# A change to a kernel

A Trainium2 kernel in raw Bass. Each change is traced through the code before it is run; then its result is given, and at the end why.

## The inputs

From the reference program:

~~~python
D_MODEL = 1024
BATCH = 1
SEQ = 128
DEPTH = 2
DEC_BATCH = 1
DEC_SEQ = 256
PAST_LEN = 128
GRID_W = 64
N_MIXERS = 2
N_HYENA_LAYERS = (DEPTH + 1) // 2
N_ATTN_LAYERS = DEPTH // 2
SHORT_CONV = 3
FILTER_HIDDEN = 64
N_BANDS = 16
POS_EMB_DIM = 1 + 2 * N_BANDS
DECAY_TARGET = 1e-2
FAST_DECAY_PCT = 0.3
SLOW_DECAY_PCT = 1.5
N_HEADS = 16
HEAD_DIM = D_MODEL // N_HEADS
WIN_ROWS = 8
WIN_COLS = 16
Q_BLOCK = 128
N_GROUPS = 4
EXPERTS_PER_GROUP = 4
N_EXPERTS = N_GROUPS * EXPERTS_PER_GROUP
TOP_K = 2
D_EXPERT = 512
DEEPNORM_ALPHA = (2 * DEPTH) ** 0.25
DEEPNORM_BETA = (8 * DEPTH) ** -0.25
LN_EPS = 1e-5
kernel_name = 'hybrid_hyena_natten_hmoe_diffusion_step'
~~~

The reference program's inputs, by name, type and shape:

~~~text
x_prompt: float32 [1, 128, 1024]
x_sample: float32 [1, 256, 1024]
cache_k: float32 [1, 1, 16, 128, 64]
cache_v: float32 [1, 1, 16, 128, 64]
c: float32 [1, 1024]
c_ctx: float32 [1024]
w_ada: float32 [2, 1024, 6144]
b_ada: float32 [2, 6144]
ln_g: float32 [2, 2, 1024]
ln_b: float32 [2, 2, 1024]
hy_w_in: float32 [1, 1024, 3072]
hy_b_in: float32 [1, 3072]
hy_conv_w: float32 [1, 3, 3072]
hy_conv_b: float32 [1, 3072]
hy_f_w1: float32 [1, 33, 64]
hy_f_b1: float32 [1, 64]
hy_f_w2: float32 [1, 64, 64]
hy_f_b2: float32 [1, 64]
hy_f_w3: float32 [1, 64, 2048]
hy_f_freq: float32 [1, 64]
hy_decay: float32 [1, 2048]
hy_d: float32 [1, 1024]
hy_w_out: float32 [1, 1024, 1024]
hy_b_out: float32 [1, 1024]
na_w_qkv: float32 [1, 1024, 3072]
na_b_qkv: float32 [1, 3072]
na_rpb: float32 [1, 16, 15, 31]
na_w_out: float32 [1, 1024, 1024]
na_b_out: float32 [1, 1024]
moe_w_group: float32 [2, 1024, 4]
moe_b_group: float32 [2, 4]
moe_w_expert: float32 [2, 1024, 16]
moe_b_expert: float32 [2, 16]
moe_w_up: float32 [2, 16, 1024, 1024]
moe_w_down: float32 [2, 16, 512, 1024]
~~~

## The kernel

This version passes the check below. Parts that the changes do not touch are left out, as marked.

~~~python
import itertools
import math
from contextlib import ExitStack
import numpy as np
import concourse.bass as bass
from concourse import mybir
D = 1024
KT = D // 128
PROMPT, SAMPLE = 128, 256
TOK = PROMPT + SAMPLE
TT = TOK // 128
COND = [0, 1, 1]
# ... lines 13 to 27 left out
TOKENS_AT = [slice(1, 1 + PROMPT), *(slice(PROMPT + 2 + k, PROMPT + 2 + k + 255, 2) for k in range(2))]
NEG = -1.0e30
RING = 6
EXTRA = 5
ADA_W, IN_W, OUT_W, QKV_W = 12, 6, 2, 6
MOE_W = 3 * EXPERTS
COND_SEG = [("cond0", 0, 0), ("cond1", 0, 1), ("cond2", 0, 2), ("cond3", 0, 3), ("cond4", 0, 11),
            ("cond5", 1, 0), ("cond6", 1, 1), ("cond7", 1, 2), ("cond8", 1, 3)]
DOTS = [[4, 5, 6, 7, 8, 9, 10], [4, 5, 6, 7, 8, 9, 10, 11]]
# ... lines 37 to 44 stand in the diff
def place_weights():
    free, held, last, loads = list(range(RING)), [], {}, {}
    for name in LOAD_ORDER:
        n = PIECES.get(name, 1)
        W_AT[name] = len(W_SLOT)
        if name.startswith("moe"):
            turn = free + [RING + 1, RING + 2, RING, RING + 3, RING + 4]
# ... lines 52 to 67 left out
def ending(l):
    return [(f"out{l}_00", 1), (f"out{l}_01", 1), (f"out{l}_10", 1), (f"xf{l}_0", 2), (f"out{l}_11", 1), (f"logit{l}_0", 1), (f"tok{l}_0", 2),
            (f"out{l}_20", 1), (f"xf{l}_1", 2), (f"out{l}_21", 1), (f"logit{l}_1", 1), (f"tok{l}_1", 2),
            (f"gf{l}", 1), (f"xf{l}_2", 2), (f"logit{l}_2", 1), (f"tok{l}_2", 2), (f"rank{l}", 1)]
G_AT = {}
_at = 0
for _name, _n in [("mlp0", 1), ("decay0", 1), ("decay1", 1), ("mlp1", 1), ("decay2", 1), ("decay3", 1),
                  ("cond0", 1), ("filt0", 4), ("cond0_sum", 1), ("cond1", 1), ("filt1", 4), ("cond1_sum", 1),
                  ("cond2", 1), ("filt2", 4), ("cond2_sum", 1), ("cond3", 1), ("cond3_sum", 1), ("xm0", 8),
                  *[p for s in range(IN_W) for p in ((f"in_{s}", 4), *([(f"filtK{q}", 4) for q in range(3)] if s == 0 else []))
                    if s < 5],
# ... lines 79 to 93 stand in the diff
V_ADA, V_CC, V_CS, V_BQK = 0, 96, 104, 112
V_BIN, V_CW, V_CB = 128, 152, 224
V_LNG, V_LNB = 248, 280
V_COLS = 312
MLP_W1, MLP_W2, MLP_COL = TOK, TOK + FH, TOK + 3 * FH
MLP_COLS = MLP_COL + 3
DFT_COLS = 2048
# ... lines 101 to 111 left out
def shape_constants():
# ... lines 113 to 125 left out
    for L in (PROMPT, SAMPLE):
        pos = np.arange(L, dtype=np.float32)[by_parity if L == SAMPLE else slice(None), None]
# ... lines 128 to 147 left out
def side_by_side(A, feat, cols):
    vectors = np.concatenate([A[n].reshape(-1, 128) for n in ("b_ada", "c_ctx", "c")]
                             + [A["na_b_qkv"][0, 0:2 * D].reshape(-1, 128)]
                             + [A[n].reshape(-1, 128) for n in ("hy_b_in", "hy_conv_w", "hy_conv_b", "ln_g", "ln_b")])
    first = np.concatenate([vectors.T, np.eye(128, dtype=np.float32), cols], axis=1)
# ... lines 153 to 157 left out
    for i, n in enumerate(("hy_f_b1", "hy_f_b2", "hy_f_freq")):
# ... lines 159 to 161 left out
    return {"k_first": np.ascontiguousarray(first, np.float32), "k_mlp": mlp, "k_cond": np.ascontiguousarray(conds, np.float32), **rows}
# ... lines 163 to 174 left out
def build(nc, A, y_prompt, y_sample, new_k, new_v):
# ... lines 176 to 180 left out
    with ctx:
# ... lines 182 to 184 left out
        RA = RING * 16384
        RX0 = RA + 12288 + 12384
        RTOK = RX0 + 12384
        RK = RTOK + 12288
        RM = RK + 24576
# ... lines 190 to 193 left out
        hT = at("hT", [128, KT, TOK], RA)
# ... lines 195 to 214 left out
        tok = at("tok", [128, TT, D], RTOK)
# ... lines 216 to 241 left out
        bv = at("bv", [128, D], RM + 8192)
# ... lines 243 to 260 left out
        order_key, order_rank, order_at, base_new = (at(n, [128, EXPERTS], RM + 3520 + 64 * i)
                                                     for i, n in enumerate(("order_key", "order_rank", "order_at", "base_new")))
# ... lines 263 to 292 left out
        x = at("x", [128, TT, D], o); o += 12288
        gate = at("gate", [128, 2, D], o)
# ... lines 295 to 297 left out
        skip = at("skip", [128, D], o); o += 8192
        first = at("first", [128, V_COLS + 136], o); o += 4 * V_COLS + 544
        VT, ident, cols = first[:, 0:V_COLS], first[:, V_COLS:V_COLS + 128], first[:, V_COLS + 128:V_COLS + 136]
# ... lines 301 to 310 left out
        ps = [ctx.enter_context(nc.psum_tensor(f"bank{i}", [128, 512], f32)) for i in range(8)]
        def sem(name):
            return ctx.enter_context(nc.semaphore(name))
        w_loaded = [sem(f"w_loaded{r}") for r in range(RING + EXTRA)]
        expert_done = [sem(f"expert_done{l}") for l in range(DEPTH)]
        group_ready = sem("group_ready")
        evacuated = [sem(f"evacuated{b}") for b in range(8)]
        first_in, x_in, filt_in, rows_in, rows_moe_in, moe_in, att_in, dft_in, skip_in, skip_ready = (
            sem(n) for n in ("first_in", "x_in", "filt_in", "rows_in", "rows_moe_in", "moe_in", "att_in", "dft_in", "skip_in", "skip_ready"))
        scond_ready, mod_ready, scond_zero = sem("scond_ready"), sem("mod_ready"), sem("scond_zero")
        cond_sum_ready = sem("cond_sum_ready")
        sb_ready, dot_done = sem("sb_ready"), sem("dot_done")
        ones_ready, in0_half, row_ready = sem("ones_ready"), sem("in0_half"), sem("row_ready")
        rows_landed = sem("rows_landed")
        marg_ready, mh_ready, decay_ready, taps_ready = (
            sem(n) for n in ("marg_ready", "mh_ready", "decay_ready", "taps_ready"))
        tap_ready = sem("tap_ready")
        mlp_in, dabs_in, hdif_ready = sem("mlp_in"), sem("dabs_in"), sem("hdif_ready")
        tmp_ready, Y_moved = sem("tmp_ready"), sem("Y_moved")
        mirror_ready = [sem(f"mirror_ready{h}") for h in range(2)]
        product_ready, row_summed = sem("product_ready"), sem("row_summed")
        ftmp_ready, hsum_ready = sem("ftmp_ready"), sem("hsum_ready")
        guards_ready, z_ready, z_used, u_ready = (
            sem(n) for n in ("guards_ready", "z_ready", "z_used", "u_ready"))
        var_ready, sd_ready, mean_ready, norm_done, ln_done, dve_step = (
            sem(n) for n in ("var_ready", "sd_ready", "mean_ready", "norm_done", "ln_done", "dve_step"))
        ex_ready, ex_done, M_ready, nb_ready, idx_ready = (
            sem(n) for n in ("ex_ready", "ex_done", "M_ready", "nb_ready", "idx_ready"))
        s_ready, max_ready, p_ready, rden_ready, t_ready, pv_done, o_evac, bias_in, pad_ready = (
            sem(n) for n in ("s_ready", "max_ready", "p_ready", "rden_ready", "t_ready", "pv_done", "o_evac",
                             "bias_in", "pad_ready"))
# ... lines 342 to 348 stand in the diff
        y_out, prompt_scaled, prompt_done = sem("y_out"), sem("prompt_scaled"), sem("prompt_done")
        token_rows = [nc.dram_tensor(f"token_rows{l}", [4 * TOK, D // 4], f32).ap() for l in range(DEPTH)]
        moe_sems = []
        for l in range(DEPTH):
            moe_sems.append({n: sem(f"{n}{l}") for n in (
                "oh_pair", "oh_ready", "gathered", "picks_ready", "list_summed", "list_ready", "hot_ready", "picks_step", "rows_named", "rows_stored", "x_added", "rows0_in", "rows1_in", "xgT_ready", "up_ready", "sa_ready",
                "he_ready", "heT_ready", "y_ready", "y_step", "y3_ready", "oh_first_ready", "ohT_ready", "srow_ready", "combined")})
# ... lines 356 to 360 left out
        def bank_spans(t):
            if t < 2:
                return [(bank_at(t, o), slice(256 * o, 256 * o + 256)) for o in range(4)]
            return [(ps[6 + h][:, :], slice(512 * h, 512 * h + 512)) for h in range(2)]
        def w_view(i, k, n):
            return ring[W_SLOT[i]][:, :].rearrange("p (k n) -> p k n", k=k)
        def cond_rows(l):
            return ring[W_SLOT[W_AT[f"sb{l}"]]]
        def summand(q, c):
            return cond_rows(0)[:, 3 * D:4 * D] if c == 0 else w_view(W_AT["dot0_9"], 4, D)[:, q, :]
# ... lines 371 to 374 left out
        def wait_weights(eng, i):
            eng.wait_ge(w_loaded[W_SLOT[i]], 16 * W_COUNT[i])
        def wait_group(eng, g):
            eng.wait_ge(group_ready, g + 1)
        def wait_evacuated(eng, g):
            eng.wait_ge(evacuated[g % 8], g // 8 + 1)
        def wait_all_evacuated(eng, end):
            for g in range(end - 8, end):
                wait_evacuated(eng, g)
        @block.sync
        def _(sp):
            def last_group(j):
                for seg, _, _ in COND_SEG:
                    if j == W_AT[seg]:
                        return G_AT[seg]
                for l in range(DEPTH):
                    if 0 <= j - W_AT[f"out{l}"] < OUT_W:
                        return G_AT[f"out{l}_2{j - W_AT[f'out{l}']}"]
                for s in range(IN_W):
                    if j == W_AT[f"in_{s}"]:
# ... lines 395 to 401 stand in the diff
                    return
                for l in range(DEPTH):
                    m = W_AT[f"moe{l}"]
                    if m <= j < m + MOE_W:
                        sp.wait_ge(expert_done[l], (j - m) // 3 + 1)
                        return
                    if j == W_AT[f"sb{l}"]:
# ... lines 409 to 411 left out
                    for r, n in enumerate(DOTS[l]):
                        if j == W_AT[f"dot{l}_{n}"]:
# ... lines 414 to 418 left out
                sp.wait_ge(group_ready, last_group(j) + 1)
            def load(i, src, k):
                wait_slot_free(i)
                sp.dma_start(w_view(i, k, 4096 // k), src.rearrange("(k p) n -> p k n", p=128)
# ... lines 423 to 430 left out
            def experts(l):
                up, down = A["moe_w_up"][l], A["moe_w_down"][l]
                first = W_AT[f"moe{l}"]
                def piece(i, src):
                    sp.dma_start(w_view(i, 4, 1024), src.rearrange("o (k p) n -> p (o k) n", p=128)
                                 ).then_inc(w_loaded[W_SLOT[i]], 16)
                S = moe_sems[l]
                def wait_used(i):
                    e, c = divmod(i, 3)
# ... lines 440 to 444 left out
                for i in range(MOE_W):
                    e, c = divmod(i, 3)
# ... lines 447 to 450 left out
                    if e < FIRST:
                        who = slice(e, e + 1)
                    elif c == 0:
                        who = bass.ds(sp.value_load(NBi[0:1, NB_ID + e:NB_ID + e + 1], min_val=0, max_val=EXPERTS - 1), 1)
                    if i < RING:
                        wait_slot_free(first + i)
                    elif i == RING and l == 0:
                        for j in range(KT):
                            wait_evacuated(sp, G_AT["inv"] + j)
                    elif i == RING or i == RING + 1:
                        sp.wait_ge(group_ready, G_AT[f"out{l}_21"] + 1)
                        if l == 1:
                            sp.wait_ge(kv_out, 32)
                    elif i == RING + 2:
                        sp.wait_ge(group_ready, G_AT[f"tok{l}_2"] + 2)
                        sp.wait_ge(ln_done, TT * (2 * l + 1))
                    elif i == RING + 3:
                        sp.wait_ge(S["rows_stored"], 48)
                        sp.wait_ge(S["gathered"], 1)
                    elif i == RING + 4:
                        sp.wait_ge(S["x_added"], 1)
                    elif i >= RING + EXTRA:
                        wait_used(i - RING - EXTRA)
                    piece(first + i, up[who, c * 512:(c + 1) * 512, :] if c < 2 else down[who, :, :])
            def rows_after_experts(l):
                sp.wait_ge(expert_done[l], EXPERTS - 1)
                for src, r in ((A["ln_g"][l, 1], 1), (A["ln_b"][l, 1], 2)):
                    sp.dma_start(rows_moe[:, r, :], bass.AP(src.tensor, src.offset, [[0, 128], [1, D]])).then_inc(rows_moe_in, 16)
            def cond(k):
                seg, l, n = COND_SEG[k]
                load(W_AT[seg], A["w_ada"][l][:, n * 512:(n + 1) * 512], 8)
            def load_named(name):
# ... lines 483 to 485 left out
                elif name == "in_0":
                    i = W_AT[name]
                    wait_slot_free(i)
                    for b, landed in enumerate((in0_half, w_loaded[W_SLOT[i]])):
                        sp.dma_start(w_view(i, 8, 512)[:, 4 * b:4 * b + 4, :],
                                     A["hy_w_in"][0][512 * b:512 * b + 512, 0:512].rearrange("(k p) n -> p k n", p=128)).then_inc(landed, 16)
                elif kind == "in":
                    load(W_AT[name], A["hy_w_in"][0][:, int(n) * 512:(int(n) + 1) * 512], 8)
                elif kind == "qkv":
                    load(W_AT[name], A["na_w_qkv"][0][:, int(n) * 512:(int(n) + 1) * 512], 8)
                elif kind.startswith("dot"):
                    l = int(kind[3:])
                    r = 512 * (int(n) - DOTS[l][0])
                    load(W_AT[name], A[f"k_ada{l}"][r:r + 512, :], 4)
                else:
                    i = W_AT[name]
                    wait_slot_free(i)
                    sp.dma_start(ring[W_SLOT[i]][:, 0:2 * D], bass.AP(A["k_cond"].tensor, A["k_cond"].offset, [[0, 128], [1, 2 * D]])
                                 ).then_inc(w_loaded[W_SLOT[i]], 16)
            sp.dma_start(first[:], A["k_first"]).then_inc(first_in, 16)
            sp.dma_start(mlp[:], A["k_mlp"]).then_inc(mlp_in, 16)
            sp.dma_start(dabs[0:1, :], bass.AP(A["hy_decay"].tensor, A["hy_decay"].offset, [[0, 1], [1, 2 * D]])).then_inc(dabs_in, 16)
            for d in range(2):
                sp.dma_start(fw3[d * FH:(d + 1) * FH, :], A["hy_f_w3"][0][:, d * D:(d + 1) * D]).then_inc(filt_in, 16)
# ... lines 510 to 515 left out
            for name in LOAD_ORDER[LOAD_ORDER.index("in_0"):LOAD_ORDER.index("out0")]:
                load_named(name)
                if name == "in_0":
                    sp.dma_start(dft[:], A["k_dft"]).then_inc(dft_in, 16)
                    sp.wait_ge(group_ready, G_AT["decay3"] + 1)
                    sp.dma_start(skip[0:1, :], bass.AP(A["hy_d"].tensor, A["hy_d"].offset, [[D, 1], [1, D]])).then_inc(skip_in, 16)
            for s in range(OUT_W):
# ... lines 523 to 529 stand in the diff
                load(W_AT["out1"] + s, A["na_w_out"][0][:, s * 512:(s + 1) * 512], 8)
            experts(1)
            rows_after_experts(1)
            for h in range(2):
                hs = slice(h * 512, (h + 1) * 512)
                sp.wait_ge(ln_done, 3 * TT + 1 + h)
                sp.dma_start(y_sample[0, 128:256, hs], x[:, 2, hs]).then_inc(y_out, 16)
            for h in range(2):
                hs = slice(h * 512, (h + 1) * 512)
                sp.wait_ge(prompt_done, h + 1)
                sp.dma_start(y_prompt[0, :, hs], x[:, 0, hs]).then_inc(y_out, 16)
            for h in range(2):
                hs = slice(h * 512, (h + 1) * 512)
# ... lines 543 to 546 left out
        def _(pool):
            def row_to_all(dst, src, n):
                return pool.dma_start(dst, bass.AP(src.tensor, src.offset, [[0, 128], [1, n]]))
            for n in range(6):
                t, h = divmod(n, 2)
# ... lines 552 to 561 left out
            i = W_AT["dot0_9"]
            wait_weights(pool, i)
            pool.wait_ge(sb_ready, 1)
            for k in range(8):
                q, c = divmod(k, 2)
                if c == 0 and q > 0:
                    pool.wait_ge(row_summed, 2 * q - 1)
                nc.gpsimd.tensor_tensor(summand(q, c), w_view(i, 4, D)[:, q, :], cond_rows(0)[:, c * D:(c + 1) * D], ALU.mult
                                        ).then_inc(product_ready, 1)
            def mirrored(r):
                hs = slice(0, 512)
# ... lines 573 to 577 left out
            for n in range(5):
                h, q = divmod(n, 3)
                hs = slice(h * 512, (h + 1) * 512)
# ... lines 581 to 587 left out
            def load_rows(l, bias):
                row_to_all(rows[:, 0, :], bias, D).then_inc(rows_in, 16)
                row_to_all(rows[:, 1, :], A["ln_g"][l, 0], D).then_inc(rows_in, 16)
            def load_beta(l):
                row_to_all(row_beta[:], A["ln_b"][l, 0], D).then_inc(rows_in, 16)
            def moe_side(l):
# ... lines 594 to 596 left out
                row_to_all(br[:, 0:4], A["moe_b_group"][l], 4).then_inc(moe_in, 16)
                row_to_all(br[:, 4:20], A["moe_b_expert"][l], 16).then_inc(moe_in, 16)
# ... lines 599 to 604 left out
                for t in range(TT):
                    for h in range(2):
                        wait_evacuated(pool, G_AT[f"tok{l}_{t}"] + h)
                    pool.dma_start(token_rows[l][512 * t:512 * t + 512, :].rearrange("(p j) n -> p (j n)", j=4), tok[:, t, :]
# ... lines 609 to 636 left out
                load_group(1, slice(1, 2), 1)
                load_group(2, slice(2, 3), 0)
                pool.wait_ge(nb_ready, l + 1)
                pool.wait_ge(evacuated[G_AT[f"gf{l}"] % 8], G_AT[f"gf{l}"] // 8 + 1)
                total = pool.value_load(NBi[0:1, NB_ALL:NB_ALL + 1], min_val=EXPERTS, max_val=MAX_BLOCKS)
                with pool.Fori(0, total >> 1) as i:
                    for b in range(2):
                        pool.wait_ge(S["xgT_ready"], i * 2 + b + 2)
                        load_group(i * 2 + b + 3, bass.ds(i * 2 + b + 3, 1), 1 - b)
            pool.wait_ge(group_ready, G_AT["inv"] + KT)
# ... lines 647 to 657 stand in the diff
                n = 128 if u < PAIRS else 384
                pool.wait_ge(rden_ready, u + 1)
                p = P[:, u % 3, 0, 0:n]
                nc.gpsimd.tensor_scalar_mul(p, p, den[:, 2 * u:2 * u + 1]).then_inc(scaled[0], 1)
            pool.wait_ge(o_evac, 6)
            pool.wait_ge(kv_out, 32)
# ... lines 664 to 667 left out
            for h in range(2):
                hs = slice(h * 512, (h + 1) * 512)
# ... lines 670 to 674 left out
        def _(pe):
            def bank(g):
                if g >= 8:
                    wait_evacuated(pe, g - 8)
                return ps[bank_of(g)]
            def mm(out, lhsT, rhs, first=True, last=True):
                return nc.tensor.matmul(out, lhsT, rhs, start=first, stop=last)
            def cond_rows_of(k):
                name, l, n0 = COND_SEG[k]
                i = W_AT[name]
                out = bank(G_AT[name])
                wait_weights(pe, i)
                w = w_view(i, 8, 512)
                for j in range(KT):
                    q = slice(32 * (j % 4), 32 * (j % 4) + 32)
                    last = mm(out[q, :], scond[:, j, :], w[:, j, :], j < 4, j >= 4)
                last.then_inc(group_ready, 1)
            def cond_sum_of(k):
                name, l, n0 = COND_SEG[k]
                out = bank(G_AT[f"{name}_sum"])
                wait_evacuated(pe, G_AT[name])
                for f in range(4):
                    last = mm(out[:, 2 * f:2 * f + 2], arow_at[l][:, n0 % 2, f * 128:(f + 1) * 128], cond_sum[:])
                last.then_inc(group_ready, 1)
            def gates(name, l, first_col, conds=(0, 1)):
                for c in conds:
                    for h in range(2):
                        g = G_AT[name] + 2 * (c - conds[0]) + h
                        out = bank(g)
                        for j in range(4):
                            col = mod[l][:, first_col + 4 * h + j, c:c + 1]
                            last = mm(out[:, j * 128:(j + 1) * 128], col.to_broadcast([128, 128]), ident[:])
                        last.then_inc(group_ready, 1)
            def transpose_tiles(name, src, count):
                for j in range(count):
                    out = bank(G_AT[name] + j)
                    for t in range(TT):
                        last = nc.tensor.transpose(out[:, t * 128:(t + 1) * 128], src[:, t, j * 128:(j + 1) * 128], ident[:])
                    last.then_inc(group_ready, 1)
            def turn_tile(name, src, t):
                for h in range(2):
                    out = bank(G_AT[name] + h)
                    for j in range(4):
                        last = nc.tensor.transpose(out[:, j * 128:(j + 1) * 128], src(4 * h + j, t), ident[:])
                    last.then_inc(group_ready, 1)
            def x_block(j, t):
                return x[:, t, j * 128:(j + 1) * 128]
            def to_tokens(name, src):
                for t in range(TT):
                    for h in range(2):
                        out = bank(G_AT[name] + 2 * t + h)
                        for j in range(4):
                            last = nc.tensor.transpose(out[:, j * 128:(j + 1) * 128], src(4 * h + j, t), ident[:])
                        last.then_inc(group_ready, 1)
            pe.wait_ge(mlp_in, 16)
            mm(bank(G_AT["mlp0"])[0:FH, 0:TOK], fw1, feat).then_inc(group_ready, 1)
            pe.wait_ge(row_ready, 1)
            pe.wait_ge(ones_ready, 1)
            def spread_decay(c):
                mm(bank(G_AT[f"decay{c}"])[:, :], ones[:], dabs[0:1, 512 * c:512 * c + 512]).then_inc(group_ready, 1)
            def filter_taps(t):
                for h in range(2):
                    for d in range(2):
                        f = slice(d * FH, (d + 1) * FH)
                        mm(bank(G_AT[f"filt{t}"] + 2 * h + d)[:, :], mh2[f, t * 128:(t + 1) * 128],
                           fw3[f, h * 512:(h + 1) * 512]).then_inc(group_ready, 1)
# ... lines 741 to 743 left out
            mm(bank(G_AT["mlp1"])[:, 0:TOK], fw2, mh1[:]).then_inc(group_ready, 1)
# ... lines 745 to 761 left out
            def spectrum_into(out, q, h, cos_src, sin_src):
                cs = slice(h * 512, (h + 1) * 512)
                for r, src in enumerate((cos_src, sin_src)):
# ... lines 765 to 770 left out
                    last.then_inc(group_ready, 1)
            pe.wait_ge(x_in, 32)
            transpose_tiles("xm0", x, KT)
            for s in range(IN_W):
                i = W_AT[f"in_{s}"]
                w = w_view(i, 8, 512)
                if s == 0:
                    pe.wait_ge(in0_half, 16)
                    for k in range(KT):
# ... lines 780 to 782 left out
                        for f in range(4):
                            last = mm(bank(G_AT["in_0"] + f)[:, 0:TOK], w[:, k, f * 128:(f + 1) * 128], hT0[:, k, :], k == 0, k == KT - 1)
                            if k == KT - 1:
                                last.then_inc(group_ready, 1)
                else:
                    wait_weights(pe, i)
                for f in range(4 if s > 0 else 0):
# ... lines 790 to 792 left out
                    last.then_inc(group_ready, 1)
                if s == 0:
# ... lines 795 to 799 left out
                    for h in range(2):
                        cs = slice(h * 512, (h + 1) * 512)
                        for r, src in enumerate((hsum, hdif)):
                            for k in range(2):
                                mm(bank(G_AT[f"filtK{1 + h}"] + 2 * r + k)[:, :], (Cs, Ss)[r][:, k, 0:128], src[:, 1 + k, cs]
                                   ).then_inc(group_ready, 1)
# ... lines 806 to 824 left out
            def sample_back(j):
# ... lines 826 to 831 left out
                last.then_inc(group_ready, 1)
# ... lines 833 to 845 left out
            wait_all_evacuated(pe, G_AT["out0_00"])
            def project_out(l, src):
                def half(t, h):
# ... lines 849 to 854 left out
                    last.then_inc(group_ready, 1)
                def turn(t):
                    for h in range(2):
# ... lines 858 to 861 left out
                        last.then_inc(group_ready, 1)
                def logits(t):
# ... lines 864 to 868 left out
                    last.then_inc(group_ready, 1)
# ... lines 870 to 892 left out
                last.then_inc(group_ready, 1)
# ... lines 894 to 896 left out
            def moe(l):
# ... lines 898 to 901 left out
                wait_evacuated(pe, G_AT[f"tok{l}_1"] + 1)
# ... lines 903 to 915 left out
                last.then_inc(group_ready, 1)
                wait_all_evacuated(pe, G_AT[f"rank{l}"] + 1)
                first = W_AT[f"moe{l}"]
                def combine(done, end=False):
                    for r in range(TT):
                        if r == 2:
                            pe.wait_ge(S["combined"], done)
                        for term in range(3):
                            for o in range(4):
                                t = ((2, 0, 1), (0, 1, 2))[o % 2][r]
                                last = mm(bank_at(t, o), ohT[32 * o:32 * o + 32, t, :], y3[32 * o:32 * o + 32, term, :], False,
# ... lines 927 to 932 left out
                def expert(e, nb, base):
                    i0 = first + 3 * e
# ... lines 935 to 937 left out
                    wup = [w_view(i0 + c, 4, 1024) for c in range(2)]
                    wd = w_view(i0 + 2, 4, 1024)
                    groups = (0, nb) if e < EXPERTS - 1 else (0, whole_pairs(base + nb) - base)
                    with pe.Fori(*groups) as b:
                        w1 = base + b + 1
                        pe.wait_ge(S["xgT_ready"], w1)
                        for k in range(KT):
# ... lines 945 to 947 left out
                            for q in range(4):
                                last = mm(ps[0][32 * q:32 * q + 32, 0:256].rearrange("s (g n) -> s g n", n=32),
# ... lines 950 to 956 left out
                        for q in range(4):
                            for o in range(4):
                                last = mm(ps[1][32 * o:32 * o + 32, 0:256], heT[:, 32 * q:32 * q + 32],
                                          wd[:, q, 256 * o:256 * o + 256], q == 0, q == 3)
                        last.then_inc(S["y_ready"], 1)
                    mm(ps[0][0:2, 0:2], ident[:, 0:2], ident[:, 0:2]).then_inc(expert_done[l], 1)
                    return nb_next
                pe.wait_ge(S["oh_ready"], 1)
                for t in range(TT):
                    for j in range(4):
                        last = mm(ps[1][32 * j:32 * j + 32, 0:256], hot[:, t, :], tok[:, t, 256 * j:256 * j + 256], t == 0, t == TT - 1)
# ... lines 968 to 970 left out
                for k in range(2):
                    for t in range(TT):
                        last = mm(ps[6 + k][:, t * 128:(t + 1) * 128], idxf[:, k, t:t + 1].to_broadcast([128, 128]), ident[:])
# ... lines 974 to 978 left out
                for n in range(2 * TT):
                    for j in range(4):
                        mm(ps[1][32 * j:32 * j + 32, 256:256 + LIST], oh_tok[:, n // TT, n % TT, :], in_group[:, n, :],
                           n == 0, n == 2 * TT - 1)
                for c in range(2):
                    picks = [n for n in range(2 * TT) if COND[n % TT] == c]
                    at_ = 256 + LIST * (1 + c)
                    for n in picks:
                        for j in range(4):
                            last = mm(ps[1][32 * j:32 * j + 32, at_:at_ + LIST], oh2[:, n // TT, n % TT, :], in_weight[:, n, :],
# ... lines 989 to 992 left out
                for h in range(2):
                    last = mm(ps[6 + h][:, :], eye_alpha[:], x[:, 2, 512 * h:512 * h + 512], True, False)
# ... lines 995 to 1005 left out
                combine(total * 2 + 1, True).then_inc(acc_ready, 1)
# ... lines 1007 to 1009 left out
            cond_rows_of(8)
            cond_sum_of(7)
            cond_sum_of(8)
            for k in (7, 8):
                wait_evacuated(pe, G_AT[f"cond{k}_sum"])
            pe.wait_ge(norm_done, 2 * TT + 2)
# ... lines 1016 to 1044 stand in the diff
                    last = nc.tensor.transpose(out[:, j * 128:(j + 1) * 128], kT[:, 4 * h + j, 0:128], ident[:])
                last.then_inc(group_ready, 1)
            pe.wait_ge(mod_ready, 5)
# ... lines 1048 to 1054 stand in the diff
                if u >= 2:
                    pe.wait_ge(p_ready if u - 2 < PAIRS else max_ready, 2 * (u - 1))
                S = [ps[2 * (u % 2) + i] for i in range(2)]
                d = [slice(DH * i, DH * i + DH) for i in range(2)]
                q = [qT[d[i], j, t * 128:(t + 1) * 128] for i in range(2)]
                if t == 0:
                    for i in range(2):
                        last = mm(S[i][:, 0:PROMPT], q[i], kT[d[i], j, 0:PROMPT])
                else:
                    for i in range(2):
                        mm(S[i][:, 0:SAMPLE], q[i], kT[d[i], j, PROMPT:TOK])
                    for i in range(2):
                        last = mm(S[i][:, SAMPLE:SAMPLE + PAST], q[i], kctxT[d[i], j, :])
                last.then_inc(s_ready, 1)
            def flip(u):
# ... lines 1070 to 1074 left out
                for i in range(2):
                    for c in range(1 if u < PAIRS else 3):
                        cs = slice(c * 128, (c + 1) * 128)
                        last = nc.tensor.transpose(ps[4 + i][:, cs], P[:, u % 3, i, cs], ident[:])
                last.then_inc(t_ready, 1)
            def weigh(u):
                t, j = divmod(u, PAIRS)
# ... lines 1082 to 1086 left out
                values = [tok[:, 0, :]] if t == 0 else [tok[:, 1, :], tok[:, 2, :], vctx[:, :]]
                for c, val in enumerate(values):
                    for i in range(2):
                        hs = slice((2 * j + i) * DH, (2 * j + i + 1) * DH)
                        last = mm(ps[6 + quad % 2][DH * i:DH * i + DH, (u % 4) * 128:(u % 4 + 1) * 128], val[:, hs],
                                  PT[:, u % 2, i, c * 128:(c + 1) * 128], c == 0, c == len(values) - 1)
# ... lines 1093 to 1104 left out
        def _(act):
# ... lines 1106 to 1109 left out
            def cond_rows_copied(k):
# ... lines 1111 to 1113 left out
                nc.scalar.activation(arow_at[l][:, n0 % 2, :], ps[bank_of(g)][:, :], ACT.Copy).then_inc(evacuated[g % 8], 1)
            def cond_sum_copied(k):
# ... lines 1116 to 1118 left out
                nc.scalar.activation(mod[l][:, 4 * n0:4 * n0 + 4, :].rearrange("p f c -> p (f c)"), ps[bank_of(g)][:, 0:8],
                                     ACT.Copy).then_inc(evacuated[g % 8], 1)
# ... lines 1121 to 1139 left out
            def condition_rows(l):
                wait_weights(act, W_AT[f"sb{l}"])
                both = cond_rows(l)[:, 0:2 * D]
                nc.scalar.activation(both, both, ACT.Silu).then_inc(sb_ready, 1)
            def spectrum_copied(q, r, h, g):
                wait_group(act, g)
                nc.scalar.activation(K[:, q, r, h * 512:(h + 1) * 512], ps[bank_of(g)][:, :], ACT.Copy).then_inc(evacuated[g % 8], 1)
            def modulate_odd(name, l, shift, scale, dst=hT):
                for j in range(1, KT, 2):
# ... lines 1149 to 1153 left out
                    last.then_inc(evacuated[g % 8], 1)
# ... lines 1155 to 1174 left out
            for n in range(24):
# ... lines 1176 to 1182 left out
                last.then_inc(evacuated[g % 8], 1)
# ... lines 1184 to 1199 left out
            for n in range(6):
                g = G_AT["ut"] + n
                wait_group(act, g)
                nc.scalar.activation(tok[:, n // 2, (n % 2) * 512:(n % 2 + 1) * 512], ps[bank_of(g)][:, :], ACT.Copy
                                     ).then_inc(evacuated[g % 8], 1)
# ... lines 1205 to 1213 left out
            def center_tile(n, t):
                act.wait_ge(mean_ready, TT * n + t + 1)
                spans = [(x[:, t, hs], hs) for hs in (slice(0, 512), slice(512, 1024))] if n % 2 == 0 else bank_spans(t)
                for i, (src, cs) in enumerate(spans):
# ... lines 1218 to 1220 left out
            def modulate_upper(name, l, shift, scale, t):
# ... lines 1222 to 1224 left out
                for j in range(4):
                    last = nc.scalar.activation(hT[:, 4 + j, t * 128:(t + 1) * 128], ps[bank_of(g)][:, j * 128:(j + 1) * 128], ACT.Identity,
                                                bias=mod[l][:, shift + 4 + j, c:c + 1], scale=mod[l][:, scale + 4 + j, c:c + 1])
                last.then_inc(evacuated[g % 8], 1)
            def rows_of(l, t):
                for h in range(2):
                    g = G_AT[f"tok{l}_{t}"] + h
                    wait_group(act, g)
                    nc.scalar.activation(tok[:, t, :].rearrange("a (j m p) -> a m j p", j=4, m=KT)[:, 4 * h:4 * h + 4, :, :],
                                         ps[bank_of(g)][:, :].rearrange("a (m j p) -> a m j p", m=4, j=4), ACT.Copy
                                         ).then_inc(evacuated[g % 8], 1)
            def moe(l):
# ... lines 1237 to 1246 left out
                nc.scalar.activation(gate_s[:].rearrange("p c n -> p (c n)"), ps[bank_of(g)][:, :], ACT.Copy).then_inc(evacuated[g % 8], 1)
# ... lines 1248 to 1264 left out
                act.wait_ge(acc_ready, l + 1)
# ... lines 1266 to 1282 left out
                if l == 0:
                    act.wait_ge(mod_ready, 4)
                    modulate_upper("xm1_1", 1, 0, 8, 1)
                    modulate_upper("xm1_2", 1, 0, 8, 2)
# ... lines 1287 to 1289 left out
            act.wait_ge(eps_ready, 1)
            act.wait_ge(mod_ready, 2)
            moe(0)
            condition_rows(1)
            for j in range(KT):
                g = G_AT["qk"] + KT + j
# ... lines 1296 to 1303 stand in the diff
                g = G_AT["kctx"] + h
                wait_group(act, g)
                nc.scalar.activation(kst[:, h * 512:(h + 1) * 512], ps[bank_of(g)][:, :], ACT.Copy).then_inc(evacuated[g % 8], 1)
            for h in range(2):
                wait_evacuated(act, G_AT["kctx"] + h)
            act.dma_start(new_k[0, 0].rearrange("h t d -> t h d"), kst[:].rearrange("t (h d) -> t h d", d=DH)
                          ).then_inc(kv_out, 16)
            units = TT * PAIRS
            def exponentials(u):
                for i in range(2):
                    m = slice(2 * u + i, 2 * u + i + 1)
# ... lines 1315 to 1337 left out
            act.wait_ge(kv_out, 32)
        @block.vector
        def _(dve):
# ... lines 1341 to 1352 left out
            def cond_done(l, first, to, seg):
                if seg is not None:
                    wait_all_evacuated(dve, seg)
                link(v.tensor_tensor(mod[l][:, first:to, :], mod[l][:, first:to, :],
                                     VT[:, V_ADA + 48 * l + first:V_ADA + 48 * l + to].unsqueeze(2
                                     ).to_broadcast([128, to - first, 2]), ALU.add))
                for a in (8, 32):
                    if first <= a < to:
# ... lines 1361 to 1367 left out
            def dot_row(l, r):
                p, q = divmod(r, 4)
                n = DOTS[l][p]
                i = W_AT[f"dot{l}_{n}"]
# ... lines 1372 to 1375 left out
                scratch = cond_rows(l)[:, 2 * D:3 * D]
                for c in range(2):
                    ins = v.tensor_tensor_reduce(scratch, w_view(i, 4, D)[:, q, :], cond_rows(l)[:, c * D:(c + 1) * D], 1.0, 0.0,
# ... lines 1379 to 1393 left out
            for n in range(2):
# ... lines 1395 to 1398 left out
                v.tensor_scalar(arg, ps[bank_of(g)][p, 0:TOK], fcol[p, n:n + 1], fcol[p, 2:3], ALU.add, ALU.mult
                                ).then_inc(evacuated[g % 8], 1)
# ... lines 1401 to 1406 left out
                for c in (2 * n, 2 * n + 1):
                    g = G_AT[f"decay{c}"]
                    wait_group(dve, g)
                    v.tensor_copy(dabs[:, 512 * c:512 * c + 512], ps[bank_of(g)][:, :]).then_inc(evacuated[g % 8], 1)
            for t in range(TT):
                dve.wait_ge(decay_ready, t + 1)
                for h in range(2):
# ... lines 1414 to 1418 left out
                    for d in range(2):
                        wait_group(dve, g + d)
                        v.tensor_tensor(ftmp[n % 2][:, d, :], ps[bank_of(g + d)][:, :],
                                        decay[:, t, d * D + h * 512:d * D + (h + 1) * 512], ALU.mult
                                        ).then_inc(evacuated[(g + d) % 8], 1)
# ... lines 1424 to 1430 left out
            def sample_spectrum(h):
                hs = slice(h * 512, (h + 1) * 512)
                for r in range(2):
# ... lines 1434 to 1438 left out
                    v.tensor_tensor(odd, a, b, ALU.subtract).then_inc(evacuated[g % 8], 1)
            cond_done(0, 0, 16, G_AT["cond3_sum"] + 1)
            v.memset(credit[:, 3:4], 0.0).then_inc(mod_ready, 1)
            def gates(name):
                for n in range(4):
                    g = G_AT[name] + n
                    wait_group(dve, g)
                    v.tensor_copy(gate[:, n // 2, (n % 2) * 512:(n % 2 + 1) * 512], ps[bank_of(g)][:, :]).then_inc(evacuated[g % 8], 1)
            def modulate_even(name, l, shift, scale, dst=hT):
                for j in range(0, KT, 2):
# ... lines 1449 to 1453 left out
                    last.then_inc(evacuated[g % 8], 1)
# ... lines 1455 to 1481 left out
            for n in range(6):
# ... lines 1483 to 1492 left out
                v.tensor_tensor(Y[:, q, 1, hs], uc[:, :], K[:, q, 1, hs], ALU.mult).then_inc(evacuated[gc % 8], 1)
                dve.wait_ge(evacuated[gc % 8], gc // 8 + 1)
                v.tensor_tensor(ytmp[n % 2][:, 1, :], us[:, :], K[:, q, 0, hs], ALU.mult).then_inc(evacuated[(gc + 1) % 8], 1)
# ... lines 1496 to 1513 left out
            for j in range(KT):
# ... lines 1515 to 1517 left out
                v.tensor_tensor(yT[:, j, PROMPT:].rearrange("p (m s) -> p s m", s=2),
                                ps[bank_of(g)][:, PROMPT:TOK].rearrange("p (s m) -> p s m", s=2),
                                x0T[:, j, PROMPT + 2:PROMPT + 2 + SAMPLE].rearrange("p (m s) -> p s m", s=2), ALU.mult
                                ).then_inc(evacuated[g % 8], 1)
# ... lines 1522 to 1534 left out
            def modulate_lower(name, l, shift, scale, t, half=0):
# ... lines 1536 to 1542 left out
                last.then_inc(evacuated[g % 8], 1)
            def add_logits(l, t):
# ... lines 1545 to 1548 left out
                ins.then_inc(evacuated[g % 8], 1)
                dve.wait_ge(evacuated[g % 8], g // 8 + 1)
            def residual(l):
# ... lines 1552 to 1562 left out
                def add_projection(t):
                    for h in range(OUT_W):
# ... lines 1565 to 1567 left out
                        v.tensor_tensor(tmp[:, h, :], ps[bank_of(g)][:, :], gate[:, COND[t], hs], ALU.mult).then_inc(evacuated[g % 8], 1)
# ... lines 1569 to 1591 left out
            def moe(l):
# ... lines 1593 to 1631 left out
                v.scalar_tensor_tensor(out=pos[:], in0=nbase[:, 16:32].unsqueeze(1).to_broadcast([128, TT, 16]),
                                       scalar=float(SLOT_TOK), in1=rk, op0=ALU.mult, op1=ALU.add).then_inc(evacuated[g % 8], 1)
# ... lines 1634 to 1738 left out
                dve.wait_ge(acc_ready, l + 1)
                for t in range(TT):
                    spans = bank_spans(t)
                    for i, (src, _) in enumerate(spans):
# ... lines 1743 to 1747 left out
                if l == 0:
                    cond_done(1, 0, 16, G_AT["cond8_sum"] + 1)
                    v.memset(credit[:, 4:5], 0.0).then_inc(mod_ready, 1)
                    center(2 * l + 1, 2)
            residual(0)
            moe(0)
            modulate_lower("xm1_0", 1, 0, 8, 0)
# ... lines 1755 to 1765 stand in the diff
                v.tensor_scalar(qT[:, j, :], ps[bank_of(g)][:, 0:TOK], VT[:, V_BQK + j:V_BQK + j + 1], DH ** -0.5,
                                ALU.add, ALU.mult).then_inc(evacuated[g % 8], 1)
                for r in (2 * j, 2 * j + 1):
                    dot_row(1, r)
            for r in range(2 * KT, DOT_ROWS[1]):
# ... lines 1771 to 1783 stand in the diff
                    wait_group(dve, g)
                    v.tensor_copy(gate[:, c, h * 512:(h + 1) * 512], ps[bank_of(g)][:, :]).then_inc(evacuated[g % 8], 1)
            units = TT * PAIRS
            def maximum(u):
                dve.wait_ge(s_ready, u + 1)
                for i in range(2):
# ... lines 1790 to 1812 left out
            def heads_out(w):
                t, half = divmod(w, 2)
# ... lines 1815 to 1835 left out
            for h in range(2):
                hs = slice(h * 512, (h + 1) * 512)
                v.scalar_tensor_tensor(out=x[:, 2, hs], in0=x[:, 2, hs], scalar=sd[:, 0, 2:3], in1=rows_moe[:, 2, hs],
                                       op0=ALU.mult, op1=ALU.add).then_inc(ln_done, 1)
            for h in range(2):
                hs = slice(h * 512, (h + 1) * 512)
# ... lines 1842 to 1844 left out
_INS = ["x_prompt", "x_sample", "cache_k", "cache_v", "c", "c_ctx", "w_ada", "b_ada", "ln_g", "ln_b",
        "hy_w_in", "hy_b_in", "hy_conv_w", "hy_conv_b", "hy_f_w1", "hy_f_b1", "hy_f_w2", "hy_f_b2", "hy_f_w3",
        "hy_f_freq", "hy_decay", "hy_d", "hy_w_out", "hy_b_out",
        "na_w_qkv", "na_b_qkv", "na_rpb", "na_w_out", "na_b_out",
        "moe_w_group", "moe_b_group", "moe_w_expert", "moe_b_expert", "moe_w_up", "moe_w_down"]
_OUTS = [("y_prompt", (1, PROMPT, D)), ("y_sample", (1, SAMPLE, D)),
         ("new_k", (1, 1, HEADS, PROMPT, DH)), ("new_v", (1, 1, HEADS, PROMPT, DH))]
def kernel(**inputs):
# ... lines 1853 to 1857 left out
    arrays["cache_kT"] = np.ascontiguousarray(arrays.pop("cache_k")[0, 0].transpose(0, 2, 1).reshape(D, PAST))
    tables, feat, cols = shape_constants()
    arrays.update(tables)
    arrays.update(side_by_side(arrays, feat, cols))
# ... lines 1862 to 1869 left out
~~~

## The check

Each version is built for the chip and then run in the instruction-level simulator with its race detector on. The run must end, and the outputs must be finite and agree with the reference within bounds. A version can fail by a data race, a semaphore race, a deadlock, NaN or inf, wrong values, a read of memory that it has not written, or a refusal by the build. The simulator fills memory that was never written with NaN and refuses most reads of bytes that still belong to an earlier tile. The race detector takes semaphore waits and drains, with what follows from them, as order. Queue order serves between TensorE's matmuls and transposes, except in the row-tile case below; on another engine it does not order a compute instruction's write after an earlier compute instruction's read, whatever the distance. It also counts as data races, when nothing orders them, two engines on one PSUM bank and 32-partition quadrant, reads included; two matmuls from different row tiles of one tiling mode into one bank and quadrant; and two Pool instructions in which different Q7 cores both read or both write the same 16 partitions, the cores being counted from each operand's start partition. A wait on an engine's compute instruction covers its earlier compute instructions. Most reads of SBUF or PSUM bytes last written under another tensor's name are refused, padding included.

## Change 1, to the kernel above

~~~diff
--- before.py
+++ after.py
@@ -37,8 +37,8 @@
 DOT_ROWS = [4 * len(pieces) for pieces in DOTS]
 LOAD_ORDER = ["cond0", "cond1", "cond2", "cond3", "in_0", "sb0", "dot0_4", "in_1", "dot0_5", "dot0_6", "in_2", "dot0_7", "in_3", "dot0_8",
               "in_4", "dot0_9", "cond4", "in_5", "dot0_10", "cond5", "cond6", "out0", "moe0", "cond7", "cond8",
-              "sb1", "qkv_0", "dot1_4", "dot1_5", "qkv_1", "dot1_6", "dot1_7", "qkv_2", "dot1_8", "dot1_9", "qkv_3", "dot1_10", "dot1_11",
-              "qkv_4", "qkv_5", "out1", "moe1"]
+              "sb1", "qkv_4", "dot1_4", "qkv_0", "dot1_5", "qkv_1", "dot1_6", "dot1_7", "qkv_2", "dot1_8", "dot1_9", "qkv_3", "dot1_10", "dot1_11",
+              "qkv_5", "out1", "moe1"]
 LAST_DOTS = [f"dot{l}_{DOTS[l][-1]}" for l in range(DEPTH)]
 PIECES = {"out0": OUT_W, "out1": OUT_W, "moe0": MOE_W, "moe1": MOE_W}
 W_AT, W_SLOT, W_COUNT, W_PREV = {}, [], [], []
@@ -79,15 +79,18 @@
                   ("cond4", 1), ("in_5", 4), ("cond4_sum", 1), ("cond5", 1),
                   ("ut", 6), ("cond5_sum", 1), ("cond6", 1), *[(f"dft{n}", 2) for n in range(6)], ("cond6_sum", 1),
                   ("inv", 8), ("gm0", 4), *ending(0),
-                  ("cond7", 1), ("cond8", 1), ("cond7_sum", 1), ("cond8_sum", 1), ("xm1_0", 2), ("xm1_1", 2), ("xm1_2", 2), ("qk", 16), ("v", 6), ("kctx", 2), ("gm1a", 2), ("gm1b", 2), *ending(1)]:
+                  ("cond7", 1), ("cond8", 1), ("cond7_sum", 1), ("cond8_sum", 1), ("xm1_0", 2), ("xm1_1", 2), ("v_00", 1), ("xm1_2", 2), ("v_01", 1), ("v_02", 1),
+                  ("qk", 16), ("v_10", 1), ("v_11", 1), ("v_12", 1), ("kctx", 2), ("gm1a", 2), ("gm1b", 2), *ending(1)]:
     G_AT[_name] = _at
     _at += _n
 APART = {G_AT[f"cond{k}{part}"]: k - 7 for k in (7, 8) for part in ("", "_sum")}
+APART.update({G_AT[name] + h: 2 * t + h for t, name in enumerate(("xm1_0", "xm1_1", "xm1_2")) for h in range(2)})
+APART.update({G_AT[f"v_0{t}"]: t for t in range(3)})
 def bank_of(g):
     if g in APART:
         return APART[g]
     shift = 0
-    for first, fixed, bank in (("out0_00", "xf0_2", 4), ("xm1_0", "xm1_0", 0), ("out1_00", "xf1_2", 4)):
+    for first, fixed, bank in (("out0_00", "xf0_2", 4), ("qk", "qk", 6), ("out1_00", "xf1_2", 4)):
         if g >= G_AT[first]:
             shift = bank - G_AT[fixed] % 8
     return (g + shift) % 8
@@ -342,7 +345,7 @@
         pt_ready = [sem(f"pt_ready{i}") for i in range(2)]
         scaled = [sem(f"scaled{i}") for i in range(2)]
         bias_in = [sem(f"bias_in{i}") for i in range(3)]
-        kv_out = sem("kv_out")
+        kv_out, bv_in = sem("kv_out"), sem("bv_in")
         spread_ready, spread_evac, wk_ready, acc_ready, eye_ready, eps_ready = (
             sem(n) for n in ("spread_ready", "spread_evac", "wk_ready", "acc_ready", "eye_ready", "eps_ready"))
         row_scaled = sem("row_scaled")
@@ -395,7 +398,7 @@
                         return G_AT[f"in_{s}"] + 3
                 for s in range(QKV_W):
                     if j == W_AT[f"qkv_{s}"]:
-                        return G_AT["qk"] + 4 * s + 3 if s < 4 else G_AT["v"] + TT * (s - 4) + TT - 1
+                        return G_AT["qk"] + 4 * s + 3 if s < 4 else G_AT[f"v_{s - 4}2"]
             def wait_slot_free(i):
                 j = W_PREV[i]
                 if j is None:
@@ -523,7 +526,7 @@
                 load(W_AT["out0"] + s, A["hy_w_out"][0][:, s * 512:(s + 1) * 512], 8)
             experts(0)
             for name in LOAD_ORDER[LOAD_ORDER.index("cond7"):LOAD_ORDER.index("out1")]:
-                if name == "qkv_1":
+                if name == "qkv_0":
                     rows_after_experts(0)
                 load_named(name)
             for s in range(OUT_W):
@@ -647,11 +650,12 @@
             load_rows(0, A["hy_b_out"])
             load_beta(0)
             moe_side(0)
+            pool.wait_ge(acc_ready, 1)
+            row_to_all(bv[:], A["na_b_qkv"][:, 2 * D:3 * D], D).then_inc(bv_in, 16)
             pool.wait_ge(ln_done, TT * 2)
             pool.dma_start(kctxT[:], A["cache_kT"].rearrange("(k p) t -> p k t", p=128)).then_inc(att_in, 16)
             pool.dma_start(vctx[:].rearrange("t (h d) -> t h d", d=DH),
                            A["cache_v"][0, 0].rearrange("h t d -> t h d")).then_inc(att_in, 16)
-            row_to_all(bv[:], A["na_b_qkv"][:, 2 * D:3 * D], D).then_inc(att_in, 16)
             pool.wait_ge(rows_landed, 1)
             nc.gpsimd.memset(bm[:, :, :, SAMPLE:], 0.0).then_inc(pad_ready, 1)
             for u in range(TT * PAIRS):
@@ -1016,29 +1020,44 @@
             turn_tile("xm1_0", x_block, 0)
             pe.wait_ge(norm_done, 2 * TT + 4)
             turn_tile("xm1_1", x_block, 1)
+            def value_steps(h, t, ks):
+                w = w_view(W_AT[f"qkv_{4 + h}"], 8, 512)
+                out = ps[bank_of(G_AT[f"v_{h}{t}"])]
+                for k in ks:
+                    last = mm(out[:, :], hT[:, k, t * 128:(t + 1) * 128], w[:, k, :], k == 0, k == KT - 1)
+                if k == KT - 1:
+                    last.then_inc(group_ready, 1)
+            wait_weights(pe, W_AT["qkv_4"])
+            wait_evacuated(pe, G_AT["xm1_0"])
+            value_steps(0, 0, range(4))
             pe.wait_ge(norm_done, 2 * TT + 6)
+            wait_evacuated(pe, G_AT["xm1_0"] + 1)
             turn_tile("xm1_2", x_block, 2)
-            for t in range(TT):
-                for h in range(2):
-                    wait_evacuated(pe, G_AT[f"xm1_{t}"] + h)
+            value_steps(0, 0, range(4, KT))
+            for h in range(2):
+                wait_evacuated(pe, G_AT["xm1_1"] + h)
+            value_steps(0, 1, range(KT))
+            for h in range(2):
+                wait_evacuated(pe, G_AT["xm1_2"] + h)
+            value_steps(0, 2, range(KT))
             for s in range(4):
                 i = W_AT[f"qkv_{s}"]
                 wait_weights(pe, i)
                 w = w_view(i, 8, 512)
                 for f in range(4):
                     out = bank(G_AT["qk"] + 4 * s + f)
+                    if s == 0 and f >= 2:
+                        wait_evacuated(pe, G_AT[f"v_0{f - 2}"])
+                    elif s == 1 and f == 0:
+                        wait_evacuated(pe, G_AT["v_02"])
                     for k in range(KT):
                         last = mm(out[:, 0:TOK], w[:, k, f * 128:(f + 1) * 128], hT[:, k, :], k == 0, k == KT - 1)
                     last.then_inc(group_ready, 1)
-            for h in range(2):
-                i = W_AT[f"qkv_{4 + h}"]
-                wait_weights(pe, i)
-                w = w_view(i, 8, 512)
-                for t in range(TT):
-                    out = bank(G_AT["v"] + TT * h + t)
-                    for k in range(KT):
-                        last = mm(out[:, :], hT[:, k, t * 128:(t + 1) * 128], w[:, k, :], k == 0, k == KT - 1)
-                    last.then_inc(group_ready, 1)
+            wait_weights(pe, W_AT["qkv_5"])
+            for t in range(TT):
+                bank(G_AT[f"v_1{t}"])
+                value_steps(1, t, range(KT))
+            wait_all_evacuated(pe, G_AT["v_10"])
             for h in range(2):
                 out = bank(G_AT["kctx"] + h)
                 for j in range(4):
@@ -1048,7 +1067,7 @@
             gates("gm1a", 1, 16, (0,))
             gates("gm1b", 1, 16, (1,))
             wait_all_evacuated(pe, G_AT["out1_00"])
-            pe.wait_ge(att_in, 48)
+            pe.wait_ge(att_in, 32)
             units = TT * PAIRS
             def scores(u):
                 t, j = divmod(u, PAIRS)
@@ -1296,8 +1315,8 @@
                 wait_group(act, g)
                 nc.scalar.activation(kT[:, j, :], ps[bank_of(g)][:, 0:TOK], ACT.Identity,
                                      bias=VT[:, V_BQK + KT + j:V_BQK + KT + j + 1]).then_inc(evacuated[g % 8], 1)
-            for g in (G_AT["v"], G_AT["v"] + TT):
-                wait_evacuated(act, g)
+            for h in range(2):
+                wait_evacuated(act, G_AT[f"v_{h}0"])
             act.dma_start(new_v[0, 0].rearrange("h t d -> t h d"), tok[:, 0, :].rearrange("t (h d) -> t h d", d=DH)
                           ).then_inc(kv_out, 16)
             for h in range(2):
@@ -1755,11 +1774,19 @@
             modulate_lower("xm1_0", 1, 0, 8, 0, 1)
             modulate_lower("xm1_1", 1, 0, 8, 1)
             modulate_lower("xm1_2", 1, 0, 8, 2)
+            def values(h, t):
+                g = G_AT[f"v_{h}{t}"]
+                hs = slice(h * 512, (h + 1) * 512)
+                wait_group(dve, g)
+                v.tensor_tensor(tok[:, t, hs], ps[bank_of(g)][:, :], bv[:, hs], ALU.add).then_inc(evacuated[g % 8], 1)
             dve.wait_ge(rows_moe_in, 32)
             for t in range(TT):
                 wait_group(dve, G_AT[f"xm1_{t}"] + 1)
                 affine_g(t, rows_moe)
                 affine_b(t, rows_moe[:, 2, :])
+            dve.wait_ge(bv_in, 16)
+            for t in range(TT):
+                values(0, t)
             for j in range(KT):
                 g = G_AT["qk"] + j
                 wait_group(dve, g)
@@ -1771,13 +1798,8 @@
                 dot_row(1, r)
             cond_done(1, 16, 48, None)
             v.memset(credit[:, 4:5], 0.0).then_inc(mod_ready, 1)
-            dve.wait_ge(att_in, 48)
-            for n in range(6):
-                g = G_AT["v"] + n
-                h, t = divmod(n, TT)
-                hs = slice(h * 512, (h + 1) * 512)
-                wait_group(dve, g)
-                v.tensor_tensor(tok[:, t, hs], ps[bank_of(g)][:, :], bv[:, hs], ALU.add).then_inc(evacuated[g % 8], 1)
+            for t in range(TT):
+                values(1, t)
             for c, name in enumerate(("gm1a", "gm1b")):
                 for h in range(2):
                     g = G_AT[name] + h
~~~

### Trace

1. Hunks in order.
- LOAD_ORDER: `qkv_4` moves in front of `dot1_4`, and `qkv_0` follows `dot1_4`. Ring slots change.
- G_AT: `v` splits into `v_00..v_12`. APART gives xm1 banks 0 to 5 and `v_0t` bank t. The shift rule is anchored on `qk` at bank 6.
- New semaphore `bv_in`.
- `last_group` for qkv_4 and qkv_5.
- `rows_after_experts(0)` runs before qkv_0.
- Pool: the `bv` DMA moves after `acc_ready` ≥ 1 and increments `bv_in`.
- PE: `value_steps`, with v_0 before qk and v_1 after it. The `att_in` wait becomes 32.
- ACT: the waits for new_v are renamed.
- DVE: `values(0,t)` before the Q loop, `values(1,t)` after `cond_done`.

2. Group numbers. Counting G_AT: out0_00=106, rank0=128, cond7=129, cond8=130, the sums 131 and 132. New: xm1_0=133,134; xm1_1=135,136; v_00=137; xm1_2=138,139; v_01=140; v_02=141; qk=142..157; v_1=158..160; kctx=161,162; gm1a=163,164; gm1b=165,166; out1_00=167. The old table also gave 167, so the ending's banks stay. The shift for qk is 6-142%8 = 0, so qk sits in banks 6,7,0,1,2,3,4,5 and again; v_1 in 6,7,0; kctx in 1,2; gm1 in 3,4,5,6.

3. Does group_ready agree with G_AT, given that PE finishes v_00 after `turn_tile("xm1_2", x_block, 2)`? The increments are: xm1_1 ends at 137, xm1_2 h0 makes 138, h1 makes 139, v_00 makes 140, v_01 141, v_02 142. The table has v_00 before xm1_2, so the counts are permuted.
- `wait_group` for 138 asks ≥139: met after both halves of xm1_2, so bank 4 is complete.
- For 139 it asks ≥140: met when v_00 ends, later than needed but sound. v_00's second half needs only xm1_0 evacuated, so there is no cycle.
- For 137 it asks ≥138, which xm1_2 h0 alone meets while v_00 is incomplete. This is the dangerous one. Its only DVE reader is `values(0, 0)`, placed after the affine loop, whose t=2 trip runs `wait_group(dve, G_AT[f"xm1_{t}"] + 1)`, i.e. ≥140. That is v_00's own increment.
The permuted count is therefore covered by an earlier wait on the same engine.

4. Accumulation of v_00. k=0 starts in bank 0; the transposes go to banks 4 and 5; k=4..7 resume without start. The PSUM page limits the clearing to the output's own bank, so the partial sum survives. Bank 0 last held xm1_0 h0, and `wait_evacuated(pe, G_AT["xm1_0"])` precedes. The data are hT k 0..3, tile 0, the lower half of that evacuation; k 4..7 follow the wait on `G_AT["xm1_0"] + 1`. DVE then reads bank 1, not bank 0, so no collision arises.

5. The other v_0 banks. v_01 in bank 1: xm1_0 h1 evacuated, waited. Its hT comes from xm1_1, both halves waited. v_02 in bank 2: xm1_1 h0 waited; hT from xm1_2 both waited. These skip `bank()`; earlier evacuations on the same semaphores are 129, 132 and 133. The first two are behind the cond_sum waits (cond7_sum waits for cond7), and 133 is waited directly.

6. qk trips. g=142: bank 6 and g=143: bank 7 were MoE accumulators of tile 2, whose reading ends under norm_done 2·TT+6 as far as the printed code shows. g=144, bank 0: `wait_evacuated(pe, G_AT["v_00"])`. g=145, bank 1: v_01 waited. g=146, bank 2: v_02 at s=1, f=0. g=147, bank 3: xm1_1 h1 waited. g=148 and 149, banks 4 and 5: xm1_2 waited. From 150 on, `bank()` waits for g-8 in the same bank. The last, 157, waits for 149.

7. Evacuation counts across engines. Sem 6: 134, 142 (DVE), 150 (ACT), 158 (DVE), 166. Each later matmul passes `bank()` on the previous one. Sem 1: 129, 137, 145, 153, 161, where 145 waits for 137. Sem 5: 133, 141, 149, 157, 165. No two increments of one semaphore can swap.

8. kctx reads all of kT. Does anything still order it? `wait_all_evacuated(pe, G_AT["v_10"])` covers 150..157, precisely the K evacuations, which the old v groups covered piecemeal. Banks 1 and 2 last held 153 and 154, included. For attention, `wait_all_evacuated(pe, G_AT["out1_00"])` covers 159..166; 166 implies 158, and v_0 was waited at qk.

9. new_v. ACT waits for 137 (sem 1 ≥18) and 158 (sem 6 ≥20). Both halves of tok tile 0 are then written.

10. Ring flow, supposing a FIFO of five slots beside sb1 (the placing lines are left out): qkv_4 B, dot1_4 C, qkv_0 D, dot1_5 E, qkv_1 F, dot1_6 B (after v_02), dot1_7 C (rows 0..3, at j=0,1), qkv_2 D, dot1_8 E (rows 4..7), dot1_9 F, qkv_3 B (rows 8..11 at j=4,5, needing only qkv_1), dot1_10 C, dot1_11 D, qkv_5 E (rows 16..19, after the Q loop). Can v_02 stall? It needs only xm1 evacuations and qkv_4. DVE's values(0,t) need rows_moe and bv, neither behind qkv_0. No cycle. `last_group(qkv_4)`+1 = 142 is v_02's actual count, and qkv_5 gives 161, also true.

11. rows_after_experts(0) is issued earlier. It keeps its own `expert_done` ≥15 wait, and layer 1 uses the same routine directly after its expert loads. The placement of rows_moe is left out.

12. `bv` and att_in. Two DMAs now count to 32, and PE waits for 32; the DVE wait on 48 is gone and DVE reads neither kctxT nor vctx in the printed lines. bv has its own semaphore, waited at 16 before `values(0, t)`. bv occupies RM+8192..RM+12288. The write used to follow ln_done 6; now only acc_ready. Could the second normalisation (center scratch, rows_moe) use those bytes? order_key and its companions stay below RM+3776; the layout of the remaining MoE tiles and of rows_moe is left out. The printed lines name no accessor of these bytes after acc_ready, but this cannot be fully closed.

13. tok is written earlier by DVE. PE's MoE reads of that region (hot matmuls, expert weights) precede group counts that DVE has waited on. Besides Pool's store of tok to token_rows, other readers in between are not printed. Operands are legal: one PSUM input, fp32 output into SBUF.

14. Weighing. The riskiest printed access is DVE's read of v_00 under a permuted count, closed by the ≥140 wait in the affine loop. The residual risk is the earlier bv DMA against unseen neighbours in RM, which would be a data race. The forecast is a pass.

Verdict before the run: it passes the check (chance of passing: 77 in 100).

### Result

The version passed the check. It also gave the right result on a Trainium2 chip.

## Why change 1 passed

A near version failed with a data race:

~~~text
RaceCondition: Single-core race (core 0)
READ(kT_70) without proper synchronization with prior op WRITE(kT_70) which is Activation instruction #222, but this READ is only synchronized with Activation instructions through #221.
Prior Instruction I-8583 : ACT Activation wait:S[group_ready]>=156 out=[dt.float32@kT_70_set+1920:[[3072, 128], [1, 384]]] in=[dt.float32@bank3_set:[[512, 128], [1, 384]], dt.float32@first_161_set+125:[[448, 128], [1, 1]], 1, 0] func=ActivationFunctionType.Identity  update:S[evacuated3]++1
[cut]
~~~

From that version to this one:

~~~diff
--- before.py
+++ after.py
@@ -1058,4 +1058,5 @@
                 bank(G_AT[f"v_1{t}"])
                 value_steps(1, t, range(KT))
+            wait_all_evacuated(pe, G_AT["v_10"])
             for h in range(2):
                 out = bank(G_AT["kctx"] + h)
~~~

The easiest place to break is the pair of `kctx` transposes, which read `kT` tiles 0..7 that ACT writes while evacuating groups 150..157. Their own `bank(...)` calls wait only for 153 and 154, and the three `bank(G_AT[f"v_1{t}"])` calls for 150..152. That leaves 155, 156 and 157 (tiles 5, 6, 7) unordered.

`wait_all_evacuated(pe, G_AT["v_10"])`, with v_10 = 158, waits for 150..157 and closes all three.

The near version lacks that line. Its message names the write: `group_ready` >=156 is group 155, `bank3`, and offset 1920 = 5·384 is tile 5. "Only synchronized ... through #221" matches tile 4, group 154. The reader is not named; likely it is the h = 1 transposes of `kT[:, 4 * h + j, 0:128]`.

Before the change no such line was needed. qk was 139..154, the six v groups 155..160 waited through `bank` for 147..152, and kctx for 153 and 154, which are all eight K evacuations. Moving three v groups ahead of qk removed three of those waits.

The deciding rule comes from the check's text and the message: a read on PE of what ACT wrote needs a wait that covers that instruction. The Trainium skill's overview likewise says engines synchronize only through semaphores.

The trace in hindsight. Step 8 decided it: it asks what still orders the `kT` reads and closes on the added wait for 150..157, the line the near version lacks. Its "the old v groups covered piecemeal" is incomplete: the old v groups covered 147..152 and the old kctx groups 153 and 154. Step 3's closing of the permuted count recounts correctly (the t = 2 wait asks >=140, v_00's own increment).

Step 10 supposed the slot order, step 12 left the bytes around `bv` open, step 13 left other `tok` readers open, and step 6 leaned on unprinted readers of banks 6 and 7. The simulator pass settles that the checker finds no deadlock or race in these. The chip run gave the right result, but does not by itself prove the order there.

To carry over. When groups are moved ahead of a block whose evacuations write an SBUF tensor, recount which of those evacuations the remaining PSUM bank-reuse waits cover before the next cross-engine read of that tensor; here each moved group took one such wait away.
